# A change to a kernel

A Trainium2 kernel in raw Bass. Each change is traced through the code before it is run; then its result is given, and at the end why.

## The inputs

From the reference program:

~~~python
D_MODEL = 1024
BATCH = 1
SEQ = 1024
DEPTH = 1
DEC_BATCH = 8
DEC_SEQ = 8
PAST_LEN = 4096
PAGE_SIZE = 128
GLA_HEADS = 4
GLA_DV = D_MODEL // (2 * GLA_HEADS)
GLA_DK = GLA_DV // 2
GLA_GATE_RANK = 16
GLA_GATE_NORMALIZER = 16.0
GLA_CHUNK = 64
DIFF_HEADS = 4
DIFF_DV = D_MODEL // (2 * DIFF_HEADS)
DIFF_DH = DIFF_DV // 2
ROPE_THETA = 10000.0
Q_BLOCK = 128
_FF_RAW = -(-8 * D_MODEL // 3)
D_FF = -(-_FF_RAW // 256) * 256
PLE_DIM = 256
EPS = 1e-6
GLA_WIDTH = GLA_HEADS * GLA_DV
DIFF_WIDTH = DIFF_HEADS * DIFF_DV
MIX_WIDTH = GLA_WIDTH + DIFF_WIDTH
IN_SIZES = (GLA_HEADS * GLA_DK, GLA_HEADS * GLA_DK, GLA_WIDTH, GLA_WIDTH, GLA_GATE_RANK,
            DIFF_HEADS * 2 * DIFF_DH, DIFF_HEADS * 2 * DIFF_DH, DIFF_WIDTH)
IN_WIDTH = sum(IN_SIZES)
kernel_name = 'hybrid_gla_diffattn_step'
F32 = jnp.float32
_drawn_inputs = setup_inputs
def setup_inputs(seed: int = 0) -> dict:
    key = jax.random.key(seed)
    ks = iter(jax.random.split(key, 40))
    n_pages = PAST_LEN // PAGE_SIZE
    n_pool = (DEC_BATCH * n_pages * 5) // 4
    def nrm(shape, scale):
        return jax.random.normal(next(ks), shape, F32) * scale
    def gain(shape):
        return 1.0 + 0.05 * jax.random.normal(next(ks), shape, F32)
    perm = jax.random.permutation(next(ks), n_pool)
    page_table = perm[:DEC_BATCH * n_pages].reshape(DEC_BATCH, n_pages).astype(jnp.int32)
    return {
        'x_prompt': nrm((BATCH, SEQ, D_MODEL), 1.0),
        'x_sample': nrm((DEC_BATCH, DEC_SEQ, D_MODEL), 1.0),
        'p_prompt': nrm((DEPTH, BATCH, SEQ, PLE_DIM), 1.0),
        'p_sample': nrm((DEPTH, DEC_BATCH, DEC_SEQ, PLE_DIM), 1.0),
        'cache_k': nrm((DEPTH, n_pool, PAGE_SIZE, DIFF_HEADS, 2, DIFF_DH), 1.0),
        'cache_v': nrm((DEPTH, n_pool, PAGE_SIZE, DIFF_HEADS, DIFF_DV), 1.0),
        'state_gla': nrm((DEPTH, DEC_BATCH, GLA_HEADS, GLA_DK, GLA_DV), 1.0),
        'page_table': page_table,
        'attn_norm_g': gain((DEPTH, D_MODEL)),
        'w_in': nrm((DEPTH, D_MODEL, IN_WIDTH), D_MODEL ** -0.5),
        'w_gk2': nrm((DEPTH, GLA_GATE_RANK, GLA_HEADS * GLA_DK), GLA_GATE_RANK ** -0.5),
        'b_gk': nrm((DEPTH, GLA_HEADS * GLA_DK), 0.1),
        'q_norm_g': gain((DEPTH, DIFF_DH)),
        'k_norm_g': gain((DEPTH, DIFF_DH)),
        'lam_params': nrm((DEPTH, 4, DIFF_DH), 0.1),
        'gla_norm_g': gain((DEPTH, GLA_DV)),
        'diff_norm_g': gain((DEPTH, DIFF_DV)),
        'w_out': nrm((DEPTH, MIX_WIDTH, D_MODEL), MIX_WIDTH ** -0.5),
        'ffn_norm_g': gain((DEPTH, D_MODEL)),
        'w_ffn_gate': nrm((DEPTH, D_MODEL, D_FF), D_MODEL ** -0.5),
        'w_ffn_up': nrm((DEPTH, D_MODEL, D_FF), D_MODEL ** -0.5),
        'w_ffn_down': nrm((DEPTH, D_FF, D_MODEL), D_FF ** -0.5),
        'ple_norm_g': gain((DEPTH, D_MODEL)),
        'w_ple_gate': nrm((DEPTH, D_MODEL, D_MODEL), D_MODEL ** -0.5),
        'w_ple_proj': nrm((DEPTH, PLE_DIM, D_MODEL), PLE_DIM ** -0.5),
    }
def setup_inputs(seed=0):
    import zlib
    import numpy as np
    out = dict(_drawn_inputs(seed))
    spreads = {}
    factors = {'gla_norm_g': 3.152, 'ple_norm_g': 24.559, 'q_norm_g': 3.163, 'diff_norm_g': 3.203}
    for name, (base, spread) in spreads.items():
        noise = np.random.default_rng([zlib.crc32(name.encode()), seed]).standard_normal(out[name].shape)
        drawn = base * np.exp(spread * noise) if base else spread * noise
        out[name] = __import__('jax').numpy.asarray(drawn.astype(out[name].dtype))
    for name, factor in factors.items():
        out[name] = (out[name] * factor).astype(out[name].dtype)
    return out
~~~

## The kernel

This version passes the check below. Parts that the changes do not touch are left out, as marked.

~~~python
import math
from contextlib import ExitStack
import numpy as np
import concourse.bass as bass
from concourse import mybir
F32 = mybir.dt.float32
F32R = mybir.dt.float32r
I32 = mybir.dt.int32
ALU = mybir.AluOpType
ACT = mybir.ActivationFunctionType
AX = mybir.AxisListType
P = 128
D = 1024
NP = 1024
DB, DS = 8, 8
NS = DB * DS
SPAN = 364
T = 3 * SPAN
KT = D // P
# ... lines 20 to 23 left out
PLE = 256
# ... lines 25 to 29 left out
TT = NP // P + 1
# ... lines 31 to 53 left out
    def at(self, name, offset, shape, dtype=F32):
        size = 4 * int(np.prod(shape[1:]))
        offset = -(-offset // 32) * 32
        return self.nc.alloc_sbuf_tensor_at(name, shape, dtype, offset=offset), offset + -(-size // 32) * 32
TB = 4 * T
BASE = 16512
O_CONST = BASE
O_RAW = O_CONST + 6144
O_HL = O_RAW + 2 * 4096
O_RB = O_HL + 3 * 8192
O_XH = O_RB + 2 * TB
O_XL = O_XH + KT * TB
# ... lines 66 to 75 left out
    m.raw, _ = m.at("w_raw", O_RAW, [P, 2, KT, P])
    m.whi, _ = m.at("w_hi", O_HL, [P, 3, KT, P], F32R)
    m.wlo, _ = m.at("w_lo", O_HL + 3 * 4096, [P, 3, KT, P], F32R)
    m.xhi, _ = m.at("x_hi", O_XH, [P, KT, T], F32R)
    m.xlo, _ = m.at("x_lo", O_XL, [P, KT, T], F32R)
    m.x_in, _ = m.at("x_in", O_U, [P, TT, D])
# ... lines 82 to 91 left out
    s0, _ = m.at("stage0", O_RB - 1024, [P, TT, P])
    s1, _ = m.at("stage1", O_RB + 3584, [P, TT, P])
# ... lines 94 to 101 left out
def f32(ap):
    return ap.bitcast(F32)
def spans(ap):
    return ap.rearrange("p (c n) -> p c n", n=SPAN)
def product(pe, out, whi, wlo, xhi, xlo, ks, between=()):
    for n, k in enumerate(ks):
        for w, x in ((whi, xhi), (whi, xlo), (wlo, xhi)):
            for c in range(3):
                ins = pe.matmul(out[:, c, 0:SPAN], w(k), x(k)[:, c * SPAN:c * SPAN + SPAN],
                                start=n == 0 and w is whi and x is xhi, stop=n == len(ks) - 1 and w is wlo)
        if n in dict(between):
            for work in dict(between)[n]:
                work()
    return ins
def input_projection(nc, io, m, ps, scr, sems):
# ... lines 117 to 127 left out
    w_hi = sems("p1_w_hi")
    w_lo = sems("p1_w_lo")
    product_done = sems("p1_product_done")
    evacuated = sems("p1_evacuated")
# ... lines 132 to 149 left out
    dense, misc = ps["dense"], ps["misc"]
# ... lines 151 to 200 left out
    with nc.Block() as block:
        @block.sync
        def _(sp):
# ... lines 204 to 210 left out
            def v_dst(t):
                new, smp = (io["new_v_prompt"], io["new_v_sample"]) if t < 4 else (scr["gv_p"], scr["gv_s"])
# ... lines 213 to 300 left out
        def _(act):
# ... lines 302 to 345 left out
            for s in range(8, 17):
# ... lines 347 to 355 left out
                if s < 16:
# ... lines 357 to 360 left out
                    act.activation(spans(m.f[:, u]), dense[u][:, :, 0:SPAN], ACT.Copy).then_inc(evacuated, 1)
                    act.wait_ge(evacuated, s + 1)
# ... lines 363 to 365 left out
                else:
                    act.activation(spans(m.g[:, 0, :]), dense[0][:, :, 0:SPAN], ACT.Copy).then_inc(evacuated, 1)
# ... lines 368 to 392 left out
            for s in range(17, NT):
                u = s % 2
                act.wait_ge(product_done, s + 1)
                if s == 20:
                    act.wait_ge(roped, 8)
                act.activation(spans(m.g[:, row_of(s), :]), dense[u][:, :, 0:SPAN], ACT.Copy if s < NT - 1 else ACT.Silu
                               ).then_inc(evacuated, 1)
# ... lines 400 to 405 left out
                if s == 23:
                    act.wait_ge(evacuated, 24)
# ... lines 408 to 411 left out
        def _(pe):
# ... lines 413 to 425 left out
            def first_tile():
                pe.wait_ge(w_lo, 1)
# ... lines 428 to 435 left out
                ins.then_inc(product_done, 1)
            def dense_tile(s, u, between=(), first=False):
                pe.wait_ge(w_lo, s + 1)
                if not first:
                    pe.wait_ge(evacuated, s - 1)
                product(pe, dense[u], lambda k: m.whi[:, u, k, :], lambda k: m.wlo[:, u, k, :],
                        lambda k: m.xhi[:, k, :], lambda k: m.xlo[:, k, :], range(KT), between
                        ).then_inc(product_done, 1)
# ... lines 444 to 452 left out
            def v_turn(t, u):
                first, second, third = turn(m.f[:, u], t * 3 + XT, (XT + 3 * u) % 2)
                return [(1, [lambda: pe.wait_ge(evacuated, t + 1), first]), (3, [second]), (5, [third])]
# ... lines 456 to 484 left out
            def gate_input(n):
                pr, c = divmod(n, 3)
                if n == 0:
                    pe.wait_ge(gk2_in, 16)
                    pe.wait_ge(taken, plan["ss", 15] + 3)
                    pe.wait_ge(evacuated, 21)
# ... lines 491 to 498 left out
        def _(dve):
# ... lines 500 to 509 left out
            def lo(s, slot):
                dve.wait_ge(w_hi, s + 1)
                dve.tensor_tensor(m.wlo[:, slot], m.raw[:, slot], f32(m.whi[:, slot]), ALU.subtract
                                  ).then_inc(w_lo, 1)
# ... lines 514 to 631 left out
    m.o_rs, _ = m.at("gla_o_rstd", o, [P, H * NS])
# ... lines 633 to 642 left out
    m.eq, _ = m.at("gla_eq", o, [P, 2, 2, NP + NS])
# ... lines 644 to 646 left out
    m.keep, _ = m.at("gla_keep", o, [P, T])
# ... lines 648 to 698 left out
def gla(nc, io, m, ps, scr, sems):
# ... lines 700 to 710 left out
    dense, misc = ps["dense"], ps["misc"]
# ... lines 712 to 721 left out
    with nc.Block() as block:
# ... lines 723 to 751 left out
        def _(act):
            def copy_kd(c, u):
# ... lines 754 to 756 left out
                act.activation(m.kds[:, u], kd_bank, ACT.Copy).then_inc(s["kd_copied"], 1)
# ... lines 758 to 918 left out
        def _(dve):
# ... lines 920 to 944 left out
            def sample_queries(dst, kind, done):
                for e in range(2):
                    r = slice(DK * e, DK * e + DK)
                    dve.scalar_tensor_tensor(dst[r, e:H:2, :], m.eq[r, :, kind, NP:NP + NS], GLA_SC,
                                             m.g[r, Q_OF:Q_OF + 2, NP:NP + NS], ALU.mult, ALU.mult).then_inc(done, 1)
# ... lines 950 to 1056 left out
NG = NPG // 4
NKV = DB * NG
LAG = NG + 1
# ... lines 1060 to 1069 left out
class Ring:
    SLOTS = 3
    def __init__(self):
# ... lines 1073 to 1079 left out
        for t in range(STEPS):
# ... lines 1081 to 1083 left out
            b, last = divmod(t - LAG - NG, NG)
# ... lines 1085 to 1091 left out
            b, last = divmod(t - NG, NG)
            if last == 0 and 0 <= b < DB:
                use(("new_s", b), "dve")
    def slot(self, key):
# ... lines 1096 to 1101 left out
def load_pages(eng, ids, cache, ring, slot, sem, n):
    for p in range(4):
        page = eng.value_load(ids[0:1, 4 * n + p:4 * n + p + 1], min_val=0, max_val=POOL - 1)
        eng.dma_start(ring[:, slot, p:p + 1, :], cache[bass.ds(page, 1)].rearrange("o t f -> t o f")).then_inc(sem, 16)
# ... lines 1106 to 1112 left out
def attention(nc, io, m, ps, scr, sems):
# ... lines 1114 to 1151 left out
        a, _ = CONST_COLS["neg"]
        a += P if i % 2 == 0 else 0
        return m.consts[:, a:a + 2 * P].rearrange("p (b n) -> p b n", b=2)
    with nc.Block() as block:
# ... lines 1156 to 1203 left out
        def _(act):
# ... lines 1205 to 1218 left out
            def copy_weights(n, q):
# ... lines 1220 to 1224 left out
                act.activation(m.wt[:, a:b], W_BANK[:, 0:b - a], ACT.Copy).then_inc(s["wt_copied"], 1)
# ... lines 1226 to 1231 left out
            def take_keys(t, h):
# ... lines 1233 to 1235 left out
                act.activation(m.kt[:, t % 2, h, :], ring_bank(("keys", t, h)), ACT.Copy).then_inc(d["ring_act"], 1)
# ... lines 1237 to 1253 left out
            def copy_os(b):
                act.wait_ge(d["ring_filled"], ring.filled(("merge", b)))
                act.activation(m.os[:, b, :], ring_bank(("merge", b))[0:32, 0:DV], ACT.Copy).then_inc(d["ring_act"], 1)
# ... lines 1257 to 1571 left out
KH = 4
# ... lines 1573 to 1579 left out
NPROD, NUNIT, NEV = 11, 8, 9
GATE_TILES = FF // P
DOWN_GROUPS = ((0, 4), (8, 4), (16, 3))
DOWN_TILES = [(g, i) for g in range(len(DOWN_GROUPS)) for i in range(KT // 2)]
TILES = GATE_TILES + len(DOWN_TILES)
FIRST_OF = [GATE_TILES + g * (KT // 2) for g in range(len(DOWN_GROUPS))]
# ... lines 1586 to 1588 left out
X_HI_FIRST, X_RAW_FIRST = 12, 4
def half_tiles(t):
    return KH if t < GATE_TILES else DOWN_GROUPS[DOWN_TILES[t - GATE_TILES][0]][1]
def ffn_sems(sems):
    names = ("w_scaled w_hi w_lo s_added product_done p1_copied evacuated h_added g_scaled u_scaled silu_done z_done z_stored "
             "x_raw x_hi x_lo ss_full rb_ln rb_done new_h_hi new_h_lo new_h_sq new_h_sum")
    s = {n: sems("p6_" + n) for n in names.split()}
# ... lines 1596 to 1599 left out
def raw_of(m, t, unit):
    k = half_tiles(t)
    u, a = {A11: (0, 0), A12: (0, k), A21: (1, 0), A22: (1, k)}[unit]
    return m.raw[:, u, a:a + k, :]
# ... lines 1604 to 1612 left out
def unit_hi(act, m, s, t, unit):
    if t:
        act.wait_ge(s["product_done"], NPROD * (t - 1) + UNIT_FREE[unit])
# ... lines 1616 to 1619 left out
    act.activation(m.uhi[unit][:, 0:half_tiles(t), :], unit_source(m, t, unit), ACT.Copy).then_inc(s["w_hi"], 1)
def unit_lo(dve, m, s, t, unit):
    dve.wait_ge(s["w_hi"], NUNIT * t + unit + 1)
    n = half_tiles(t)
    dve.tensor_tensor(m.ulo[unit][:, 0:n, :], unit_source(m, t, unit), f32(m.uhi[unit][:, 0:n, :]), ALU.subtract
                      ).then_inc(s["w_lo"], 1)
def unit_sums(dve, m, s, t):
    for u in range(2):
        wait_raw(dve, s, t, u)
    if t:
        dve.wait_ge(s["w_lo"], NUNIT * t)
    for n, (out, a, b, op) in enumerate(((S1, A21, A22, ALU.add), (S3, A11, A21, ALU.subtract),
                                         (S2, S1, A11, ALU.subtract), (S4, A12, S2, ALU.subtract))):
# ... lines 1633 to 1635 left out
def cols(x, c):
    return x[:, c * SPAN:c * SPAN + SPAN]
def hcols(m, k0, c, n=KH):
    return m.h[:, k0:k0 + n, c * SPAN:c * SPAN + SPAN]
def dense_memory(m):
    m.h, o = m.at("h", O_U, [P, KT, T])
    second = O_U + KT * TB + 32
    m.xr, o = m.at("x_again", second, [P, TT, D])
    m.osqs, _ = m.at("sample_o_sq", O_U, [P, H * DV])
    both, o = m.at("rstd_and_products", O_RB, [P, 2, T])
    m.rb = m.acc = both[:, 0]
    m.p1, m.r, m.r7 = (both[:, 1, n * SPAN:n * SPAN + SPAN] for n in range(3))
    assert o <= O_XH, o
    group = 3 * KH * SPAN * 4
    parts = {}
    for name, dtype in (("", F32R), ("_raw", F32)):
        parts["hi" + name, 0], o = m.at("x_first_hi" + name, second, [P, 3, KH, SPAN], dtype)
        parts["lo" + name, 0], o = m.at("x_first_lo" + name, second + group, [P, 3, KH, SPAN], dtype)
        parts["hi" + name, 1], _ = m.at("x_second_hi" + name, O_XH, [P, 6, KH, SPAN], dtype)
        parts["lo" + name, 1], _ = m.at("x_second_lo" + name, O_XL, [P, 6, KH, SPAN], dtype)
    assert o == second + KT * TB and 2 * group == KT * TB
# ... lines 1657 to 1659 left out
    unit = KH * P * 4
    m.uhi, m.ulo = [], []
    for n, at in enumerate(UNIT_AT):
        start = O_HL + 2 * unit * at if at < 6 else o + 2 * unit * (at - 6)
        m.uhi.append(m.at(f"unit_hi{n}", start, [P, KH, P], F32R)[0])
        m.ulo.append(m.at(f"unit_lo{n}", start + unit, [P, KH, P], F32R)[0])
    m.sraw, o = m.at("unit_sums", o + 4 * unit, [P, 4, KH, P])
    g, o = m.at("ffn_gate", o, [P, T])
    u, o = m.at("ffn_hidden", o, [P, T])
    m.gt7, m.u = g[:, :], u[:, :]
    m.squares = [both[:, 1], g[:, :]]
# ... lines 1671 to 1685 stand in the diff
    return m.squares
H_ORDER = (0, 1, 4, 2, 3, 5, 6, 7)
def last_squares(m):
    return [m.gt7, m.u] * 3 + [m.squares[0], m.gp[:, 0]]
def new_sum(dve, m, s, n):
    dve.wait_ge(s["new_h_sq"], n + 1)
    if n == 0:
        dve.tensor_copy(m.acc[:, :], last_squares(m)[0]).then_inc(s["new_h_sum"], 1)
    else:
        dve.wait_ge(s["new_h_sum"], n)
        dve.tensor_tensor(m.acc[:, :], m.acc[:, :], last_squares(m)[n], ALU.add).then_inc(s["new_h_sum"], 1)
def new_square(act, m, s, n):
    act.activation(last_squares(m)[n], m.h[:, n], ACT.Square).then_inc(s["new_h_sq"], 1)
def new_hi(act, m, s, n):
    n = H_ORDER[n]
    act.activation(m.hhi[:, n], m.h[:, n], ACT.Copy).then_inc(s["new_h_hi"], 1)
def new_lo(dve, m, s, n):
    dve.wait_ge(s["new_h_hi"], n + 1)
    n = H_ORDER[n]
    dve.tensor_tensor(m.hlo[:, n], m.h[:, n], f32(m.hhi[:, n]), ALU.subtract).then_inc(s["new_h_lo"], 1)
# ... lines 1706 to 1716 left out
def rstd_pe(pe, m, ps, s):
    for q in range(3):
        if q == 2:
            pe.wait_ge(s["rb_ln"], 1)
        pe.matmul(ps["misc"][q % 2][:, 0:SPAN], const(m, "ones"), m.acc[:, q * SPAN:q * SPAN + SPAN],
                  start=True, stop=True).then_inc(s["ss_full"], 1)
def rstd_act(act, m, ps, s):
    for q in range(3):
        act.wait_ge(s["ss_full"], q + 1)
        act.activation(m.rb[:, q * SPAN:q * SPAN + SPAN], ps["misc"][q % 2][:, 0:SPAN], ACT.Ln, scale=1.0 / D,
# ... lines 1727 to 1729 left out
def mixer(nc, io, m, ps, scr, sems):
    names = ("w_scaled w_hi w_lo product_done evacuated g_hi g_lo o_sq o_ss o_ln o_rstd o_normed o_turned o_hi "
# ... lines 1732 to 1739 left out
    dense, misc = ps["dense"], ps["misc"]
# ... lines 1741 to 1744 left out
    last = m.a_o[0:NS, TT - 1, :]
    last_ss = m.a_ss[0:NS, TT - 1, :]
    def sync(sp):
        sp.wait_ge(os_stored, 16 * H)
        sp.dma_start(last, scr["os"]).then_inc(os_in, 16)
        for g, (a, b) in enumerate(groups[:2]):
# ... lines 1751 to 1753 left out
        with sp.Fori(0, 3) as i:
            for u in range(2):
                sp.wait_ge(s["w_lo"], 2 * i + (u + 1))
                sp.dma_start(m.raw[:, u], w_dram[:, :, bass.ds(2 * i * P + (2 + u) * P, P)]).then_inc(w_in[u], 16)
        for u, name in enumerate(("w_ffn_gate", "w_ffn_up")):
            sp.wait_ge(s["w_lo"], 7 + u)
            sp.dma_start(m.raw[:, u], io[name].rearrange("o (k p) n -> p (o k) n", p=P)[:, :, 0:P]
                         ).then_inc(ffn_w_in[u], 16)
    def gpsimd(gp):
        def scale(u, gains, done):
            gp.tensor_tensor(m.raw[:, u], m.raw[:, u], gains.unsqueeze(2).broadcast_to([P, KT, P]), ALU.mult
                             ).then_inc(done, 1)
# ... lines 1766 to 1772 left out
    def scalar(act):
        def hi(n, u):
            act.wait_ge(s["w_scaled"], n + 1)
            if not (isinstance(n, int) and n < 2):
                act.wait_ge(s["product_done"], n - 1)
            act.activation(m.whi[:, u], m.raw[:, u], ACT.Copy).then_inc(s["w_hi"], 1)
        def o_hi(j):
            w = tokens_of(j)
            act.wait_ge(s["o_turned"], j + 1)
            act.activation(m.xhi[:, 4:8, j * P:j * P + w], misc[j % 2].rearrange("p (h t) -> p h t", t=P)[:, :, 0:w],
                           ACT.Copy).then_inc(s["o_hi"], 1)
        def take_x(first, end):
            for n in range(first, end, 2):
                k, (c0, cn) = x_steps[n][0], CHUNKS[x_steps[n][1]]
                act.wait_ge(s["x_turned"], n + 1)
                act.activation(m.h[:, k, c0:c0 + cn], misc[0][:, 0:cn], ACT.Copy).then_inc(x_taken[0], 1)
        hi(0, 0)
        for h in range(H):
            act.activation(m.xhi[:, h], m.g[:, 4 + h], ACT.Copy).then_inc(s["g_hi"], 1)
        o_hi(0)
        o_hi(1)
        act.wait_ge(s["o_ss"], 1)
        act.activation(last_ss, last_ss, ACT.Ln, scale=1.0 / DV, bias=m.eps[0:NS, :]).then_inc(s["o_ln"], 1)
        act.wait_ge(s["o_ln"], 1)
        act.activation(last_ss, last_ss, ACT.Exp, scale=-0.5).then_inc(s["o_rstd"], 1)
        for j in range(2, TT):
# ... lines 1799 to 1806 stand in the diff
        for n in range(KT):
            if 4 <= n + 2 < KT:
                hi(n + 2, n % 2)
            if n == KT - 1:
                break
            act.wait_ge(s["evacuated"], n + 1)
            h_square(act, m, s, n, two_squares(m))
            if n < KH:
                act.activation(m.x_first[0][:, 0:2, n, :], spans(m.h[:, n])[:, 0:3:2, :], ACT.Copy).then_inc(f["x_hi"], 1)
            if n == KH:
                act.wait_ge(f["x_raw"], 1)
                act.activation(m.xhi7[X1], m.xlof[X1], ACT.Copy).then_inc(f["x_hi"], 1)
# ... lines 1819 to 1821 left out
    def tensor(pe):
        def turn_o(j):
# ... lines 1824 to 1826 left out
            if j == TT - 1:
# ... lines 1828 to 1832 left out
        def ready(k):
            if k < H:
                pe.wait_ge(s["g_lo"], k + 1)
            elif k == H:
                pe.wait_ge(s["pad_set"], 2)
                pe.wait_ge(s["o_lo"], TT)
        def turn_x(n):
# ... lines 1840 to 1843 left out
            if n < 2:
                pe.wait_ge(s["o_lo"], TT)
# ... lines 1846 to 1851 left out
        def dense_tile(n, u, between=()):
            pe.wait_ge(s["w_lo"], n + 1)
            if not (isinstance(n, int) and n < 2):
                pe.wait_ge(s["evacuated"], n - 1)
            product(pe, dense[u], lambda k: m.whi[:, u, k, :], lambda k: m.wlo[:, u, k, :],
                    lambda k: m.xhi[:, k, :], lambda k: m.xlo[:, k, :], range(KT), between
                    ).then_inc(s["product_done"], 1)
        def turns(first, ks):
            return [(k, [lambda n=n: turn_x(n) for n in (first + 2 * i, first + 2 * i + 1)])
                    for i, k in enumerate(ks)]
# ... lines 1862 to 1870 left out
    def vector(dve):
        def g_lo(h):
            dve.wait_ge(s["g_hi"], h + 1)
            dve.tensor_tensor(m.xlo[:, h], m.g[:, 4 + h], f32(m.xhi[:, h]), ALU.subtract).then_inc(s["g_lo"], 1)
        def o_lo(j):
            w = tokens_of(j)
            dve.wait_ge(s["o_hi"], j + 1)
            dve.tensor_tensor(m.xlo[:, 4:8, j * P:j * P + w],
                              misc[j % 2].rearrange("p (h t) -> p h t", t=P)[:, :, 0:w],
                              f32(m.xhi[:, 4:8, j * P:j * P + w]), ALU.subtract).then_inc(s["o_lo"], 1)
        def lo(n, u):
            dve.wait_ge(s["w_hi"], n + 1)
            dve.tensor_tensor(m.wlo[:, u], m.raw[:, u], f32(m.whi[:, u]), ALU.subtract).then_inc(s["w_lo"], 1)
# ... lines 1884 to 1886 left out
        dve.memset(f32(m.xhi[:, 4:8, NP + NS:T]), 0.0).then_inc(s["pad_set"], 1)
        dve.memset(f32(m.xlo[:, 4:8, NP + NS:T]), 0.0).then_inc(s["pad_set"], 1)
        dve.wait_ge(os_in, 16)
        dve.tensor_tensor(m.osqs[0:NS, :], last, last, ALU.mult).then_inc(s["o_sq"], 1)
# ... lines 1891 to 1896 left out
        v = last.rearrange("p (h v) -> p h v", v=DV)
        dve.tensor_tensor(v, v, last_ss.unsqueeze(2).broadcast_to([NS, H, DV]), ALU.mult).then_inc(s["o_normed"], 1)
        for j in range(4, TT):
            o_lo(j)
        lo(1, 1)
        dve.memset(m.h[:, :, NP + NS:T], 0.0).then_inc(s["pad_set"], 1)
        dve.wait_ge(s["pad_set"], 3)
        def take_x(first, end):
            for n in range(first, end, 2):
                k, (c0, cn) = x_steps[n][0], CHUNKS[x_steps[n][1]]
                dve.wait_ge(s["x_turned"], n + 1)
                dve.tensor_copy(m.h[:, k, c0:c0 + cn], misc[1][:, 0:cn]).then_inc(x_taken[1], 1)
            dve.wait_ge(x_taken[0], end // 2)
            dve.wait_ge(x_taken[1], end // 2)
        def evac(n):
# ... lines 1912 to 1921 stand in the diff
        def first_lo(n):
            dve.wait_ge(f["x_hi"], n + 1)
            dve.tensor_tensor(m.x_first[1][:, 0:2, n, :], spans(m.h[:, n])[:, 0:3:2, :],
                              f32(m.x_first[0][:, 0:2, n, :]), ALU.subtract).then_inc(f["x_lo"], 1)
        first_lo(0)
        first_lo(1)
        for n in range(2, KT):
# ... lines 1929 to 1933 left out
            if n < KH:
                first_lo(n)
            if n == KH - 1:
                dve.wait_ge(s["evacuated"], KH)
                dve.tensor_tensor(m.xlof[X1], hcols(m, 0, 1), hcols(m, 0, 0), ALU.subtract).then_inc(f["x_raw"], 1)
            if n == KH:
                dve.wait_ge(f["x_hi"], KH + 1)
                dve.tensor_tensor(m.xlo7[X1], m.xlof[X1], f32(m.xhi7[X1]), ALU.subtract).then_inc(f["x_lo"], 1)
# ... lines 1942 to 1947 left out
def ffn(nc, io, m, ps, scr, sems):
# ... lines 1949 to 1954 left out
    bank = [ps["all"][:, b, 0:SPAN] for b in range(8)]
# ... lines 1956 to 1959 left out
    last = TILES - 1
    before_group = [t - 1 for t in FIRST_OF]
    def epoch(t):
        return FIRST_OF.index(t)
    def x_hi_count(e, slot):
        return X_HI_FIRST + 9 * e + X_HI_B[slot]
    def x_lo_count(e, slot):
        return X_HI_FIRST + 9 * e + X_LO_B[slot]
# ... lines 1968 to 1970 left out
    def sync(sp):
        def load(t, u):
            sp.wait_ge(s["s_added"], 4 * t)
            sp.wait_ge(s["w_lo"], NUNIT * (t - 1) + (A12 if u == 0 else A22) + 1)
            if t < GATE_TILES:
                sp.dma_start(m.raw[:, u], columns[u][:, :, t * P:t * P + P]).then_inc(w_in[u], 16)
            elif t < TILES:
# ... lines 1978 to 1980 left out
                sp.dma_start(m.raw[:, u, 0:2 * k, :], w_down[:, f0:f0 + 2 * k, c:c + P]).then_inc(w_in[u], 16)
            else:
                sp.dma_start(m.raw[:, u], w_ple[:, :, u * P:u * P + P]).then_inc(ple_w_in[u], 16)
# ... lines 1984 to 1986 left out
        def load_x(n, dst, t, free, half, c):
            f0, k = DOWN_GROUPS[epoch(t + 1)]
            sp.wait_ge(s["product_done"], NPROD * t + free)
# ... lines 1990 to 1993 left out
        for t in range(TILES):
            new = t in before_group
# ... lines 1996 to 2023 left out
    def scalar(act):
        def x_hi(slot, source, n=KH):
            act.activation(m.xhi7[slot][:, 0:n, :], source, ACT.Copy).then_inc(s["x_hi"], 1)
        def x_hi_sum(slot, raw):
            act.wait_ge(s["x_raw"], raw)
            x_hi(slot, m.xlof[slot])
        def z_hi(t, slot):
# ... lines 2031 to 2034 left out
            raw = {B13: 1, B21: 3, X3: 1, X2: 2, X1: 3, X4: 4}.get(slot)
            if raw is not None:
                act.wait_ge(s["x_raw"], X_RAW_FIRST + 4 * e + raw)
            x_hi(slot, m.xlof[slot][:, 0:k, :], k)
        def copy_p1(t):
            act.wait_ge(s["product_done"], NPROD * t + 1)
            if t:
                act.wait_ge(s["evacuated"], NEV * (t - 1) + 4)
            act.activation(m.p1, bank[0], ACT.Copy).then_inc(s["p1_copied"], 1)
# ... lines 2044 to 2046 left out
        def square(n):
            t = FIRST_OF[-1] + n // 2
            act.wait_ge(s["evacuated"], NEV * (t + 1))
            act.wait_ge(s["h_added"], 3 * (t + 1 - GATE_TILES))
            if 2 <= n < 6:
                act.wait_ge(s["new_h_sum"], n - 1)
# ... lines 2053 to 2057 left out
        act.activation(m.xhi7[B23][:, KH - 1:KH, :], hcols(m, KT - 1, 2, 1), ACT.Copy).then_inc(s["x_hi"], 1)
# ... lines 2059 to 2069 left out
        for t in range(TILES):
            new, first = t in before_group, t in FIRST_OF
# ... lines 2072 to 2098 left out
        for n in range(6):
            act.wait_ge(s["product_done"], NPROD * last + (5, 5, 5, 9, 9, 9)[n])
            new_hi(act, m, s, n)
            if n >= 3 and n < 5:
                act.wait_ge(ple_w_scaled, n - 2)
                act.activation(m.whi[:, n - 3], m.raw[:, n - 3], ACT.Copy).then_inc(ple_w_hi, 1)
    def tensor(pe):
        pe.wait_ge(mixer_done, KT - 1)
        def tile(t):
            k, ev = half_tiles(t), NEV * (t - 1)
            for n, (unit, slot, b, start) in enumerate(PRODUCTS):
                if n == 0 or unit != PRODUCTS[n - 1][0]:
                    pe.wait_ge(s["w_lo"], NUNIT * t + unit + 1)
                free = {0: 2, 4: 3, 6: 5, 7: 4, 8: 7, 9: 8, 10: 9}.get(n)
                if t and free:
                    pe.wait_ge(s["evacuated"], ev + free)
                if t == 0:
                    if n == 4:
                        pe.wait_ge(mixer_done, KT)
                    pe.wait_ge(s["x_lo"], X_HI_A.get(slot, 5))
                    if n == 9:
                        pe.wait_ge(s["rb_ln"], 3)
                if t in FIRST_OF:
                    pe.wait_ge(s["x_lo"], x_lo_count(epoch(t), slot))
# ... lines 2123 to 2129 left out
                ins.then_inc(s["product_done"], 1)
# ... lines 2131 to 2135 left out
    def vector(dve):
        def x_lo(slot, source, hi_count, n=KH):
# ... lines 2138 to 2140 left out
        def x_raw(slot, a, b, op, n=KH):
            dve.tensor_tensor(m.xlof[slot][:, 0:n, :], a, b, op).then_inc(s["x_raw"], 1)
        def z_raw(t, slot):
            e, n = epoch(t), half_tiles(t)
            raw = X_RAW_FIRST + 4 * e
            done = NPROD * (t - 1)
            first, second = m.xhif[B21][:, 0:n, :], m.xhif[B13][:, 0:n, :]
            b11, b21 = m.xlof[B11][:, 0:n, :], m.xlof[B21][:, 0:n, :]
            if slot == X3:
                dve.wait_ge(x_in[2], 16 * (e + 1))
                dve.wait_ge(x_in[4], 16 * (e + 1))
                dve.wait_ge(s["product_done"], done + 7)
                x_raw(X3, second, first, ALU.subtract, n)
            elif slot == X2:
                dve.wait_ge(x_in[0], 16 * (e + 1))
                dve.wait_ge(s["x_raw"], raw + 1)
                dve.wait_ge(s["product_done"], done + 8)
                x_raw(X2, m.xlof[X3][:, 0:n, :], b11, ALU.add, n)
            elif slot == X1:
                dve.wait_ge(s["product_done"], done + 9)
                x_raw(X1, first, b11, ALU.subtract, n)
            else:
                dve.wait_ge(x_in[1], 16 * (e + 1))
                dve.wait_ge(s["x_raw"], raw + 2)
                dve.wait_ge(s["product_done"], done + 10)
# ... lines 2166 to 2172 left out
        def evacuate(t, product, count, out, a, b, op):
            dve.wait_ge(s["product_done"], NPROD * t + product + 1)
            if count:
                dve.wait_ge(s["evacuated"], NEV * t + count)
            dve.tensor_tensor(out, a, b, op).then_inc(s["evacuated"], 1)
# ... lines 2178 to 2199 left out
        def common(t):
            dve.wait_ge(s["p1_copied"], t + 1)
            if t:
                dve.wait_ge(s["evacuated"], NEV * t)
            if t > GATE_TILES:
                dve.wait_ge(s["h_added"], 3 * (t - GATE_TILES))
# ... lines 2206 to 2208 left out
        def bottom_right(t):
# ... lines 2210 to 2212 left out
            else:
# ... lines 2214 to 2216 left out
                dve.wait_ge(s["evacuated"], NEV * t + 6)
                dve.tensor_tensor(h, h, m.r7, ALU.add).then_inc(s["h_added"], 1)
        def bottom_left(t):
            if t < GATE_TILES:
                evacuate(t, 9, 0, cols(m.u, 0), m.r7, bank[6], ALU.subtract)
                dve.wait_ge(s["evacuated"], NEV * t + 8)
                u = m.u[:, 0:2 * SPAN]
                dve.tensor_tensor(u, u, m.rb[:, 0:2 * SPAN], ALU.mult).then_inc(s["u_scaled"], 1)
            else:
                h = cols(m.h[:, pair_of(t)[1]], 0)
                dve.wait_ge(s["h_added"], 3 * (t - GATE_TILES) + 1)
                evacuate(t, 9, 0, m.r7, m.r7, bank[6], ALU.subtract)
                dve.wait_ge(s["evacuated"], NEV * t + 8)
                dve.tensor_tensor(h, h, m.r7, ALU.add).then_inc(s["h_added"], 1)
        def top_right(t):
            if t < GATE_TILES:
                g = cols(m.gt7, 1)
                evacuate(t, 10, 7, g, m.r, bank[7], ALU.add)
                dve.wait_ge(s["evacuated"], NEV * t + 9)
                dve.tensor_tensor(g, g, cols(m.rb, 1), ALU.mult).then_inc(s["g_scaled"], 1)
            else:
                h = cols(m.h[:, pair_of(t)[0]], 1)
                evacuate(t, 10, 7, h, h, bank[7], ALU.add)
                dve.wait_ge(s["evacuated"], NEV * t + 9)
                dve.tensor_tensor(h, h, m.r, ALU.add).then_inc(s["h_added"], 1)
# ... lines 2242 to 2246 left out
        x_lo(B23, hcols(m, KH, 2, KH - 1), X_HI_A[B23] - 1, KH - 1)
        dve.wait_ge(s["x_hi"], X_HI_A[B23])
        dve.tensor_tensor(m.xlo7[B23][:, KH - 1:KH, :], hcols(m, KT - 1, 2, 1), f32(m.xhi7[B23][:, KH - 1:KH, :]),
                          ALU.subtract).then_inc(s["x_lo"], 1)
        x_raw(X3, hcols(m, 4, 1), hcols(m, 0, 1), ALU.subtract)
# ... lines 2252 to 2258 left out
        x_raw(X4, m.xlof[X2], hcols(m, 4, 0), ALU.subtract)
# ... lines 2260 to 2266 left out
        for t in range(TILES):
            new, first = t in before_group, t in FIRST_OF
# ... lines 2269 to 2288 left out
            if first:
# ... lines 2290 to 2295 left out
                if t == GATE_TILES:
                    hidden(t - 1)
                unit_sums(dve, m, s, t + 1)
                unit_lo(dve, m, s, t + 1, S3)
                bottom_right(t)
                bottom_left(t)
# ... lines 2302 to 2308 stand in the diff
                unit_sums(dve, m, s, t + 1)
                unit_lo(dve, m, s, t + 1, A11)
                unit_lo(dve, m, s, t + 1, A12)
            third_of_second(t)
            if t == last:
                for n in (0, 1):
                    dve.wait_ge(s["product_done"], NPROD * t + 6)
# ... lines 2316 to 2318 left out
                dve.wait_ge(s["product_done"], NPROD * t + 8)
                new_lo(dve, m, s, 2)
                bottom_right(t)
                for n in (3, 4):
                    dve.wait_ge(s["product_done"], NPROD * t + 9)
                    new_lo(dve, m, s, n)
                bottom_left(t)
                dve.wait_ge(s["product_done"], NPROD * t + 10)
                dve.wait_ge(ple_w_hi, 1)
                dve.tensor_tensor(m.wlo[:, 0], m.raw[:, 0], f32(m.whi[:, 0]), ALU.subtract).then_inc(ple_w_lo, 1)
                new_lo(dve, m, s, 5)
                break
            if t < last:
                unit_lo(dve, m, s, t + 1, A21)
            if new:
# ... lines 2334 to 2342 left out
            if t < last:
# ... lines 2344 to 2346 left out
            if t < last:
                unit_lo(dve, m, s, t + 1, S2)
            bottom_right(t)
            if t < last:
                unit_lo(dve, m, s, t + 1, S1)
            bottom_left(t)
            if t < last:
                unit_lo(dve, m, s, t + 1, A22)
        top_right(last)
        dve.wait_ge(ple_w_hi, 2)
        dve.tensor_tensor(m.wlo[:, 1], m.raw[:, 1], f32(m.whi[:, 1]), ALU.subtract).then_inc(ple_w_lo, 1)
    return sync, gpsimd, scalar, tensor, vector
def embedding(nc, io, m, ps, scr, sems):
# ... lines 2360 to 2366 stand in the diff
    dense, misc = ps["dense"], ps["misc"]
    ident = const(m, "ident")
    thirds = [(0, 3), (3, 6), (6, 9)]
    PT = 6
    def p_bank(n):
        width = 4 * P if n < 4 else NS
        return ps["all"][:, (5, 3, 4, 6, 7, 7)[n], (n == 5) * NS:(n == 5) * NS + width]
    w_gate = io["w_ple_gate"].rearrange("o (k p) n -> p (o k) n", p=P)
# ... lines 2375 to 2381 stand in the diff
                     ).then_inc(s["p_in"], 16)
        for f in range(2):
            sp.wait_ge(s["w_lo"], f + 1)
            sp.dma_start(m.raw[:, f], w_proj[:, f, :].rearrange("p (n c) -> p n c", c=P)).then_inc(w_in[f], 16)
        def load(n, u):
            sp.wait_ge(s["w_lo"], n + 1)
            sp.dma_start(m.raw[:, u], w_gate[:, :, bass.ds(n * P, P)]).then_inc(w_in[u], 16)
        def store(n, u):
            sp.wait_ge(s["taken"], n * 3 + (PT + 3))
            sp.dma_start(io["y_prompt"].rearrange("o (j p) d -> p (o j) d", p=P)[:, :, bass.ds(n * P, P)],
                         m.ys[:, u, 0:TT - 1, :]).then_inc(stored[u], 16)
            sp.dma_start(io["y_sample"].rearrange("b s d -> (b s) d")[:, bass.ds(n * P, P)], m.ys[0:NS, u, TT - 1, :]
# ... lines 2394 to 2405 left out
    def gpsimd(gp):
        def scale(n, u):
            gp.wait_ge(w_in[u], n * 16 + 48)
            gp.tensor_tensor(m.raw[:, u], m.raw[:, u], gain(m, "ple").unsqueeze(2).broadcast_to([P, KT, P]),
# ... lines 2410 to 2413 left out
    def scalar(act):
        def hi(n, u):
# ... lines 2416 to 2418 left out
            act.activation(m.whi[:, u], m.raw[:, u], ACT.Copy).then_inc(s["w_hi"], 1)
        act.wait_ge(done["evacuated"], NEV * TILES)
        act.wait_ge(done["h_added"], 3 * (TILES - GATE_TILES))
        for n in (6, 7):
            new_hi(act, m, new, n)
        act.preload_act_table_set("natural_log_exp_and_others")
        for n in range(PT):
            c0, cn = CHUNKS[n // 2]
            act.wait_ge(s["filled"], n + 1 if n < 4 else PT)
            act.activation(m.phi[:, n % 2, c0:c0 + cn], p_bank(n), ACT.Copy).then_inc(s["p_hi"], 1)
        for n in (6, 7):
# ... lines 2430 to 2435 stand in the diff
            act.wait_ge(s["gate_scaled"], n + 1)
            act.activation(m.gt, m.gt, ACT.Sigmoid).then_inc(s["sigmoid_done"], 1)
        with act.Fori(0, 3) as i:
            for u in range(2):
                hi(2 * i + (2 + u), u)
                sigmoid(2 * i + u)
        sigmoid(6)
        sigmoid(7)
    def tensor(pe):
        def turn_p(n):
            if n == 0:
                pe.wait_ge(s["p_in"], 32)
            pe.wait_ge(done["evacuated"], NEV * (TILES - 1) + (3, 5, 7, 8, 9, 9)[n])
            for j in ((0, 1, 2, 3), (4, 5, 6, 7), (8,))[n // 2]:
                w = tokens_of(j)
                ins = pe.transpose(p_bank(n)[:, j % 4 * P:j % 4 * P + w],
                                   m.p_in[0:w, j, n % 2 * P:n % 2 * P + P], ident[0:w, 0:w])
            ins.then_inc(s["filled"], 1)
        def turn(n, u):
# ... lines 2455 to 2461 left out
            parts = [lambda q=q, a=a, b=b: third(q, a, b) for q, (a, b) in enumerate(thirds)]
            return [(3, [lambda: pe.wait_ge(s["y_done"], n + 1), parts[0]]), (5, [parts[1]]), (6, [parts[2]])]
        def tile(n, u, between=()):
            pe.wait_ge(s["w_lo"], n + 1 if n < 2 else n + 3)
            if n:
                pe.wait_ge(s["gate_scaled"], n)
            product(pe, dense[0], lambda k: m.whi[:, u, k, :], lambda k: m.wlo[:, u, k, :],
                    lambda k: m.hhi[:, k, :], lambda k: m.hlo[:, k, :], H_ORDER if n == 0 else range(KT), between
                    ).then_inc(s["gate_done"], 1)
            if n:
                pe.wait_ge(s["gated"], n)
            else:
                pe.wait_ge(s["taken"], PT)
                pe.wait_ge(new["new_h_sum"], KT)
                rstd_pe(pe, m, ps, s)
                pe.wait_ge(s["pad_set"], 2)
                pe.wait_ge(s["w_lo"], 4)
            product(pe, dense[1], lambda k: proj(m.pwhi, n, k), lambda k: proj(m.pwlo, n, k),
                    lambda k: m.phi[:, k, :], lambda k: m.plo[:, k, :], range(2)).then_inc(s["proj_done"], 1)
        def proj(w, n, k):
            return w[:, k, n, :]
        for n in range(PT):
            turn_p(n)
        pe.wait_ge(new["new_h_lo"], 1)
        tile(0, 0, [(k, [lambda k=k: pe.wait_ge(new["new_h_lo"], k + 2)]) for k in range(KT - 1)])
        for n in range(1, KT):
            tile(n, n % 2, turn(n - 1, 1 - n % 2))
        for _, parts in turn(7, 1):
            for part in parts:
                part()
    def vector(dve):
        def lo(n, u):
            dve.wait_ge(s["w_hi"], n + 1 if isinstance(n, int) and n < 2 else n + 3)
            dve.tensor_tensor(m.wlo[:, u], m.raw[:, u], f32(m.whi[:, u]), ALU.subtract).then_inc(s["w_lo"], 1)
        for n in (6, 7):
            new_lo(dve, m, new, n)
        dve.memset(f32(m.phi[:, :, NP + NS:T]), 0.0).then_inc(s["pad_set"], 1)
        dve.memset(f32(m.plo[:, :, NP + NS:T]), 0.0).then_inc(s["pad_set"], 1)
        for n in range(PT):
            c0, cn = CHUNKS[n // 2]
# ... lines 2502 to 2508 stand in the diff
            dve.wait_ge(s["w_hi"], f + 3)
            dve.tensor_tensor(m.pwlo[:, f], m.raw[:, f], f32(m.pwhi[:, f]), ALU.subtract).then_inc(s["w_lo"], 1)
        dve.wait_ge(s["rb_done"], 1)
        def stage(n, u, uses=None):
            if uses is not None:
                dve.wait_ge(stored[u], 32 * uses)
            for q, (a, b) in enumerate(thirds):
                dve.wait_ge(s["filled"], n * 3 + (PT + q + 1))
                full = min(b, TT - 1)
                bank = misc[(u + q) % 2]
                ins = dve.tensor_copy(m.ys[:, u, a:full, :],
                                      bank[:, 0:(full - a) * P].rearrange("p (j c) -> p j c", c=P))
                if b == TT:
                    ins = dve.tensor_copy(m.ys[0:NS, u, b - 1, :], bank[0:NS, 2 * P:3 * P])
                ins.then_inc(s["taken"], 1)
        def scaled(n):
# ... lines 2525 to 2527 left out
            dve.tensor_tensor(spans(m.gt), dense[0][:, :, 0:SPAN], spans(m.rb[:, :]), ALU.mult
                              ).then_inc(s["gate_scaled"], 1)
        def result(n, u):
# ... lines 2531 to 2534 left out
            dve.tensor_tensor(spans(m.gp[:, u]), spans(m.gt), dense[1][:, :, 0:SPAN], ALU.mult
# ... lines 2536 to 2610 left out
def step_program(nc, io):
    with ExitStack() as stack:
# ... lines 2613 to 2619 left out
        scr = {name: nc.dram_tensor(f"scratch_{name}", shape, F32, kind="Internal").ap()
# ... lines 2621 to 2647 left out
def kernel(**inputs):
# ... lines 2649 to 2665 left out
    for name, v in host.items():
        arrays[f"in_{name}"] = np.ascontiguousarray(v)
        io[name] = nc.dram_tensor(f"in_{name}", v.shape, mybir.dt.from_np(v.dtype), kind="ExternalInput").ap()
    for name, shape, _ in _OUTS:
        io[name] = nc.dram_tensor(f"out_{name}", shape, F32, kind="ExternalOutput").ap()
# ... lines 2671 to 2673 left out
~~~

## The check

Each version is built for the chip and then run in the instruction-level simulator with its race detector on. The run must end, and the outputs must be finite and agree with the reference within bounds. A version can fail by a data race, a semaphore race, a deadlock, NaN or inf, wrong values, a read of memory that it has not written, or a refusal by the build. The simulator fills memory that was never written with NaN and refuses most reads of bytes that still belong to an earlier tile.

## Change 1, to the kernel above

~~~diff
--- before.py
+++ after.py
@@ -1671,15 +1671,18 @@
     assert o <= END, o
     m.hhi, o = m.at("h_hi", second, [P, KT, T], F32R)
     m.hlo, _ = m.at("h_lo", O_XL, [P, KT, T], F32R)
-    m.phi, o = m.at("p_hi", O_XH, [P, 2, T], F32R)
+    slot = KH * SPAN * 4
+    m.p_in, o = m.at("p_in", O_XH, [P, TT, PLE])
+    m.pwlo, _ = m.at("w_proj_lo", O_XH, [P, 2, KT, P], F32R)
+    assert o <= O_XH + 2 * slot, o
+    m.phi, o = m.at("p_hi", O_XH + 2 * slot, [P, 2, T], F32R)
+    assert o <= O_XH + 4 * slot, o
     m.plo, o = m.at("p_lo", o, [P, 2, T], F32R)
-    m.pwhi, o = m.at("w_proj_hi", o, [P, 2, KT, P], F32R)
-    m.pwlo, o = m.at("w_proj_lo", o, [P, 2, KT, P], F32R)
-    assert o <= O_XL, o
+    assert o <= O_XH + 5 * slot, o
     o = second + KT * TB + 32
     three, o = m.at("ple_gate_and_y", o, [P, 3, T])
     m.gt, m.gp = three[:, 0], three[:, 1:3]
-    m.p_in, _ = m.at("p_in", o, [P, TT, PLE])
+    m.pwhi, _ = m.at("w_proj_hi", o, [P, 2, KT, P], F32R)
     m.ys, o = m.at("y_stage", o, [P, 2, TT, P])
     assert o <= END, o
 def two_squares(m):
@@ -1799,8 +1802,9 @@
             o_hi(j)
         hi(1, 1)
         act.wait_ge(s["g_lo"], H)
-        take_x(0, 16)
+        take_x(0, 4)
         hi(2, 0)
+        take_x(4, 16)
         take_x(16, 24)
         hi(3, 1)
         act.wait_ge(s["x_turned"], 24)
@@ -1912,10 +1916,11 @@
             dve.wait_ge(s["product_done"], n + 1)
             dve.tensor_tensor(spans(m.h[:, n]), spans(m.h[:, n]), dense[n % 2][:, :, 0:SPAN], ALU.add
                               ).then_inc(s["evacuated"], 1)
-        take_x(1, 16)
+        take_x(1, 4)
         evac(0)
+        take_x(5, 6)
         lo(2, 0)
-        take_x(17, 24)
+        take_x(7, 24)
         evac(1)
         lo(3, 1)
         h_sum(dve, m, s, 0, two_squares(m))
@@ -2302,7 +2307,7 @@
                 for unit in (S2, S1, A22):
                     unit_lo(dve, m, s, t + 1, unit)
                 continue
-            if FIRST_OF[-1] < t:
+            if FIRST_OF[-1] < t < last:
                 for n in pair_of(t - 1):
                     new_sum(dve, m, s, n)
             if t < last:
@@ -2360,7 +2365,7 @@
     names = ("w_scaled w_hi w_lo p_in p_hi pad_set filled taken gate_done proj_done gate_scaled sigmoid_done "
              "gated y_done ss_full rb_ln rb_done")
     s = {n: sems("p7_" + n) for n in names.split()}
-    done = {n: sems("p6_" + n) for n in ("evacuated", "h_added", "w_lo")}
+    done = {n: sems("p6_" + n) for n in ("evacuated", "h_added", "w_lo", "product_done")}
     new = {"new_" + n: sems("p6_new_" + n) for n in ("h_sq", "h_sum", "h_hi", "h_lo")}
     w_in = [sems(f"p7_w_in{u}") for u in range(2)]
     stored = [sems(f"p7_stored{u}") for u in range(2)]
@@ -2375,7 +2380,7 @@
     w_proj = io["w_ple_proj"].rearrange("o (f p) n -> p (o f) n", p=P)
     def sync(sp):
         sp.wait_ge(done["w_lo"], NUNIT * TILES)
-        sp.wait_ge(new["new_h_sum"], 6)
+        sp.wait_ge(done["product_done"], NPROD * (TILES - 1) + 6)
         sp.dma_start(m.p_in[:, 0:TT - 1, :], io["p_prompt"].rearrange("a b (j p) d -> p (a b j) d", p=P)
                      ).then_inc(s["p_in"], 16)
         sp.dma_start(m.p_in[0:NS, TT - 1, :], io["p_sample"].rearrange("a b s d -> (a b s) d")
@@ -2430,6 +2435,8 @@
             new_square(act, m, new, n)
         for f in range(2):
             act.wait_ge(w_in[f], 32)
+            if f == 0:
+                act.wait_ge(new["new_h_sum"], 6)
             act.activation(m.pwhi[:, f], m.raw[:, f], ACT.Copy).then_inc(s["w_hi"], 1)
         rstd_act(act, m, ps, s)
         def sigmoid(n):
@@ -2502,7 +2509,7 @@
             dve.wait_ge(s["p_hi"], n + 1 if n < 4 else PT)
             dve.tensor_tensor(m.plo[:, n % 2, c0:c0 + cn], p_bank(n), f32(m.phi[:, n % 2, c0:c0 + cn]),
                               ALU.subtract).then_inc(s["taken"], 1)
-        for n in (6, 7):
+        for n in range(4, KT):
             new_sum(dve, m, new, n)
         dve.wait_ge(new["new_h_sum"], KT)
         for f in range(2):
~~~

### Trace

1. The hunks, in order.
 - `dense_memory`: `p_in` and `pwlo` move to O_XH, `phi` to O_XH + 2·slot, `plo` follows. `pwhi` moves to the offset after `three`, where `p_in` was.
 - Mixer `scalar`: `take_x(0, 16)` is split around `hi(2, 0)`.
 - Mixer `vector`: `take_x` becomes 1..4, 5..6 and 7..24 around `evac(0)` and `lo(2, 0)`.
 - FFN `vector`: the `new_sum` pair at t == last is dropped.
 - Embedding: `done` gains `product_done`; the `p_in` load waits on that in place of `new_h_sum` 6.
 - Embedding `scalar`: `new_h_sum` ≥ 6 before the first `pwhi` write.
 - Embedding `vector`: `new_sum` covers 4..7 in place of 6, 7.

2. Sizes at O_XH. slot = 4·364·4 = 5824. `p_in` is 9·256·4 = 9216 and `pwlo` 2·8·128·4 = 8192, both within 11648. `phi` is 2·1092·4 = 8736, so 11648..20384, below 23296. `plo` ends at 29120 = 5·5824, which the last assert accepts with equality. The offsets 11648 and 20384 are multiples of 32, so no rounding upsets this.

3. Does `pwlo` overwrite a live `p_in`? DVE writes `pwlo` after its PT loop, whose last waits are `p_hi` ≥ 6. ACT raises `p_hi` to 6 only after `filled` ≥ PT, that is after the last transpose that read `p_in`. That alias is ordered.

4. Is `p_in` loaded over second-half x operands still in use? The load waits for `NPROD * (TILES - 1) + 6`, so six of eleven products of the last tile are complete. Which slots the later products read lies in the omitted PRODUCTS table; this stays undecided. `phi` and `plo` are written after ACT's `evacuated` ≥ NEV·TILES, so all products are complete there.

5. Moved sums. FIRST_OF[-1] is GATE_TILES + 8 and last is GATE_TILES + 11. Under `FIRST_OF[-1] < t < last`, t = GT+9 and GT+10 sum n = 0, 1 and 2, 3. `square(4)` needs `new_h_sum` 3 and `square(5)` needs 4, both met at GT+10. Embedding then sums 4, 5, 6, 7, each waiting for its `new_h_sq`. No index is lost or doubled.

6. Could ACT's new wait for `new_h_sum` 6 hang? DVE reaches sums 4 and 5 after the `plo` loop, which needs `p_hi`; ACT issues all six of those before it, and squares 6 and 7 too. `p_hi` needs `filled`, which PE raises from `p_in` 32. The SP loads no longer need sums. The chain has no cycle.

7. Is that wait needed and enough for `pwhi` against FFN data? Squares 0 to 5 alternate between `gt7` and `u`. With the two extra units (8192 bytes) and `sraw` (8192) placed from about second + KT·TB, `gt7` and `u` start near +16384 and +20768; `pwhi` covers about +13152..21344. It touches both squares. Sums 4 and 5 are their last readers, and `new_h_sum` ≥ 6 marks both complete.

8. Mixer hunks. `evac(0)` needs only the three chunks of k = 0 if the steps go k-major; `x_steps` itself is not printed. Steps 0..3 are taken, with `x_taken` ≥ 2 on both sides. ACT step 4 now stands behind `hi(2, 0)`, which needs `product_done` 1. If PE turned step 6 inside tile 0, it could need step 4 taken and would block; the list of turns per tile is left out, so nothing is concluded. `lo(2, 0)` needs `w_hi` 3, and ACT issues that before step 4, with no dependence on `lo(2, 0)`.

9. The `pwhi` placement: `m.pwhi, _ = m.at("w_proj_hi", o, [P, 2, KT, P], F32R)` discards its end, and `m.ys, o = m.at("y_stage", o, [P, 2, TT, P])` uses the same `o`. So from a common base, `pwhi` holds bytes 0..8192 and `ys` bytes 0..9216. The old tenant, `p_in`, was finished with before `ys` was first written. How long does `pwhi` live? `product(pe, dense[1], lambda k: proj(m.pwhi, n, k), ...)` runs in every tile n = 0..7, and `proj` is `w[:, k, n, :]`. It lives to the last tile.

10. Byte map. `pwhi[:, k, n]` starts at 4096k + 512n. `ys[:, u, j]` starts at 4608u + 512j. Stage u = 0 thirds write 0..1536, 1536..3072 and 3072..4608; stage u = 1 thirds write 4608..6144, 6144..7680 and 7680..9216.

11. First trips. Tile 0's projection reads bytes 0..512 and 4096..4608. Stage 0 waits for `filled`, raised by transposes issued on PE after that projection; the Trainium skill's TensorE page says matmuls complete in program order, so tile 0 is safe. Tile 1's gate product carries `turn(0, 0)`; stage(0, 0) third 0 then copies y into 0..1536. Tile 1 reads `pwhi[:, 0, 1]` at 512..1024. No reload of `pwhi` stands anywhere: ACT writes it once, before the loop. Those weights are replaced by y values.

12. Is each such write ordered with the later PE read? Thirds 0 and 2 share `misc[u % 2]`, so PE presumably waits for third 0's `taken` before third 2; that line is omitted. Third 1 uses the other bank, next needed only by the following turn's first third.

13. Middle trip, tile 3. `turn(2, 0)` fills the thirds inside its gate product. Stage(2, 0) third 1 writes 1536..3072. Tile 3's projection reads `pwhi[:, 0, 3]` at 1536..2048. Before it PE waits `gated` ≥ 3, which is tile 2's result, earlier than stage 2. Its turn's `taken` reuse concerns third 0. Nothing printed makes the read follow or precede third 1's copy.

14. Could DVE order close it by placing stage(2) after `result(3)`, behind `proj_done`? Then third 2's reuse of third 0's bank could not be released before the projection starts, so stage 2 has to run during tile 3. Tile 4 repeats the case: stage(3, 1) third 1 writes 6144..7680, and `pwhi[:, 1, 4]` is 6144..6656. The last tile, n = 7, reads `pwhi[:, 0, 7]` at 3584..4096 and `pwhi[:, 1, 7]` at 7680..8192; third 2 of the u = 0 and u = 1 stages covers both.

15. Ranking. The overlap of `ys` with live `pwhi` is certain. It spoils values from tile 1, and leaves DVE copies and PE weight reads of the same bytes unordered by tile 3 or sooner. With the detector on, the race is expected to be reported before outputs are compared; wrong values are the alternative.

Verdict before the run: it fails with a data race (chance of passing: 4 in 100).

### Result

The version read memory that it had not written, or went out of bounds.

~~~text
RuntimeError: Attempt to read data for sbuf tensor w_proj_hi_164 (id: 121) accessed memory that's potentially conflicting with
  - y_stage_165 (line 57, 
~~~

## Trying a fix

Step 9 found it: `w_proj_hi` in the message is `pwhi`, `y_stage` is `ys`, placed at the same `o`; the text is cut after "line 57,". `pwhi` needs 8192 bytes of its own through tile 7. Packing `phi` after `p_in` makes that room below O_XL.

~~~diff
--- before.py
+++ after.py
@@ -1676,12 +1676,13 @@
     m.pwlo, _ = m.at("w_proj_lo", O_XH, [P, 2, KT, P], F32R)
     assert o <= O_XH + 2 * slot, o
-    m.phi, o = m.at("p_hi", O_XH + 2 * slot, [P, 2, T], F32R)
+    m.phi, o = m.at("p_hi", o, [P, 2, T], F32R)
     assert o <= O_XH + 4 * slot, o
     m.plo, o = m.at("p_lo", o, [P, 2, T], F32R)
     assert o <= O_XH + 5 * slot, o
+    m.pwhi, o = m.at("w_proj_hi", o, [P, 2, KT, P], F32R)
+    assert o <= O_XL, o
     o = second + KT * TB + 32
     three, o = m.at("ple_gate_and_y", o, [P, 3, T])
     m.gt, m.gp = three[:, 0], three[:, 1:3]
-    m.pwhi, _ = m.at("w_proj_hi", o, [P, 2, KT, P], F32R)
     m.ys, o = m.at("y_stage", o, [P, 2, TT, P])
     assert o <= END, o
~~~

From O_XH, `p_in` ends at 9216, `phi` at 17952, `plo` at 26688 and `pwhi` at 34880, below 34944. The `evacuated` wait puts ACT's writes of `phi` and `pwhi` after the last products; `plo` follows `p_hi`. Of the embedding's tiles, `pwlo` shares bytes only with the finished `p_in`. The `new_h_sum` 6 wait becomes surplus but harmless. The remaining risk is the early `p_in` load, since the slots of the later products are not printed. Chance of passing: 86 in 100.

The patched version passed the check.

The run confirms the patch, though not on a chip: it cures the fault by giving `pwhi` bytes of its own, ending 64 bytes below `O_XL`. The early `p_in` load and the change's order of work stay. Two of its placements are given up: the start of `phi` at `2 * slot`, and `pwhi` behind `three`, which goes back below `O_XL`. The wait for `new_h_sum` 6, left in, guards nothing in `pwhi` now. The mixer hunks were not tested alone.

## Why change 1 failed

The deciding rule is the check's statement that most reads of bytes holding another tile's data are refused. Before the change the shared place held `p_in`, whose last reads, the transposes, preceded the first `ys` write.

By the code a chip would be harmed too (not run): y values replace weights that are never reloaded, so later projections are wrong.

The trace in hindsight. Steps 9 to 11 found the cause; step 15 classed it wrongly. It said "the race is expected to be reported before outputs are compared" and weighed only race against wrong values. The check's own refusal was not weighed, although step 11 had the needed order of write and later read.

The race that step 15 expected rests on step 13, tile 3's read of 1536..2048 against `stage(2, 0)`. Third 1 of `stage(0, 0)`, which writes 1536..3072, had already put foreign content there. Any such race lay in the same overlap, and the patched version has none of it, since `pwhi` left that region.

The map of step 2 also showed the room for a repair: bytes 9216..11648 lay idle behind `p_in`, and 29120..34944 behind `plo`. Neither gap holds 8192 bytes, but closing the first makes the second large enough.

To carry over. When a buffer moves into a region that another tile shares, compare its last read with the other tile's first write. If a foreign write is ordered between the buffer's own last write of those bytes and a later read of them, expect this checker's stale-tile refusal, and place it ahead of a later race on the same bytes.
